# A change to a kernel

A Trainium2 kernel in raw Bass. Each change is traced through the code before it is run; then its result is given, and at the end why.

## The inputs

From the reference program:

~~~python
D_MODEL = 1024
BATCH = 1
SEQ = 512
DEPTH = 1
D_CONV = D_MODEL
CONV_WIDTH = 3
N_HEADS = 16
HEAD_DIM = 64
D_ATTN = N_HEADS * HEAD_DIM
ATTN_PATTERNS = ((128, 1), (512, 4), (2048, 16))
QB = 128
IN_COLS = 4 * D_CONV + 4 * D_ATTN + 2 * D_MODEL
EPS = 1e-6
NEG_INF = -1e30
FORCE_SCORE = 1e9
ROPE_THETA = 500000.0
Q_BLOCK = 128
A_HEADS = 8
A_KV_HEADS = 2
A_HEAD_DIM = 64
A_ROPE_DIM = A_HEAD_DIM // 4
CMP_LEN = 32
CMP_STRIDE = 16
CMP_HIDDEN = 256
SLC_LEN = 64
SLC_TOPK = 16
WINDOW = 512
A_WIDTH = A_HEADS * A_HEAD_DIM
A_KV_WIDTH = A_KV_HEADS * A_HEAD_DIM
B_HEADS = 8
Q_LORA = 256
KV_LORA = 128
B_NOPE = 64
B_ROPE = 32
B_V = 64
B_QK = B_NOPE + B_ROPE
B_WIDTH = B_HEADS * B_V
MIX_WIDTH = A_WIDTH + B_WIDTH
IN_SIZES = (A_WIDTH, A_KV_WIDTH, A_KV_WIDTH, A_KV_WIDTH, A_KV_WIDTH, A_KV_WIDTH, A_KV_WIDTH,
            3 * A_HEADS, Q_LORA, KV_LORA, B_ROPE)
IN_WIDTH = sum(IN_SIZES)
P_HEADS = 8
N_KEYS = 128
N_EXPERTS = N_KEYS * N_KEYS
P_KEY_DIM = 256
P_TOPK = 16
def setup_inputs(seed=0):
    out = dict(first_inputs(seed))
    for name, value in second_inputs(seed + 1).items():
        if name != "x":
            out[name + "_2"] = value
    return out
def setup_inputs(seed=0):
    import zlib
    import numpy as np
    out = dict(_drawn_inputs(seed))
    spreads = {}
    factors = {'norm_g': 3.433,
     'b_merge': 8.0,
     'norm1_gain_2': 3.031,
     'nsa_q_gain_2': 8.0,
     'nsa_kc_gain_2': 8.0,
     'nsa_ks_gain_2': 8.0,
     'nsa_kw_gain_2': 8.0,
     'mla_q_lora_gain_2': 5.789,
     'mla_kv_lora_gain_2': 5.125,
     'mla_q_gain_2': 6.065,
     'mla_k_gain_2': 5.643,
     'out_gain_a_2': 5.417,
     'out_gain_b_2': 5.332,
     'norm2_gain_2': 8.0,
     'peer_w_q_2': 5.375,
     'peer_sub_keys_2': 5.353,
     'peer_u_2': 5.925,
     'peer_v_2': 5.339}
    for name, (base, spread) in spreads.items():
        noise = np.random.default_rng([zlib.crc32(name.encode()), seed]).standard_normal(out[name].shape)
        drawn = base * np.exp(spread * noise) if base else spread * noise
        out[name] = __import__('jax').numpy.asarray(drawn.astype(out[name].dtype))
    for name, factor in factors.items():
        out[name] = (out[name] * factor).astype(out[name].dtype)
    return out
~~~

## The kernel

This version passes the check below. Parts that the changes do not touch are left out, as marked.

~~~python
from contextlib import ExitStack
import concourse.bass as bass
import numpy as np
# ... lines 4 to 9 stand in the diff
ACT = mybir.ActivationFunctionType
AX = mybir.AxisListType.X
P = 128
T = 512
TT = T // P
D = 1024
KC = D // P
EPS = 1e-6
NEG = -1e30
LOWEST = -3e38
J_A = 0
J_B = J_A + 64
J_C = J_B + 32
J_D = J_C + 8
J_E = J_D + 14
J_F = J_E + 8
J_U = J_F + 16
J_V = J_U + P
GROUPS = 16
GJ = 8
JOBS = J_V + GROUPS * GJ
U_FIRST = 4
U_TILE = 17
U_GATES = U_FIRST + TT * U_TILE
DT = T - P
U_REST = U_GATES + DT // 8
RING = 4
ROWS = 8
HI_AHEAD = 3
DOTS_GATES = 2
DOTS_REST = 1
DOTS_V = 1
V_HEAD = 3
V_WEIGHTS = GJ * V_HEAD + 1
QUADS = {32 + r * 86 // 31: r for r in range(32)}
SEEN_GATES = DOTS_GATES * DT // 8
SEEN_U = SEEN_GATES + DOTS_REST * (P - U_REST)
V_DOTS = (P - SEEN_U) // DOTS_V
AHEAD = 2
LATE = 3
N_CMP = 31
CMP_LEN = 32
CMP_STRIDE = 16
QOFF = [0, 128, 384, 768]
QW = [128, 256, 384, 512]
QALL = 1280
PAIR_STEPS = [[(0, 0), (1, 128)], [(2, 0)], [(3, 0)]]
PAIR_AT = [(0, 384), (384, 384), (768, 512)]
FIRST_BANK = [(4, 5), (6, 7), (4, 5)]
MASKED = [4, 6, 8]
SCALE_A = 64.0 ** -0.5
SCALE_B = 96.0 ** -0.5
CONST = {}
def _consts():
    parts, at = [], 0
    def put(name, a):
        nonlocal at
# ... lines 67 to 87 left out
    put("iota", np.tile(np.arange(P), (P, 1)))
# ... lines 89 to 130 left out
def two_layer_kernel(nc, tiles, x_t, consts, gains, alibi, positions, cmp_w1, cmp_w2, w_uq, w_ukv,
                     sub_keys, peer_u, peer_v, gates_dram, acts_dram, out, out_rows):
    ctx = ExitStack()
    with ctx:
        def sem(name):
            return ctx.enter_context(nc.semaphore(name))
        KB = 1024
        base = nc.sbuf_base if isinstance(nc.sbuf_base, int) else 0
        base = (base + 255) // 256 * 256
        def at(name, place, shape, dt=F32):
            return nc.alloc_sbuf_tensor_at(name, shape, dt, offset=base + int(place))
# ... lines 142 to 165 left out
        waited = cols("waited", 3)
# ... lines 167 to 188 left out
        R = (place + 63) // 64 * 64
# ... lines 190 to 198 left out
        prob = at("prob", A0 + 4 * ROW, [P, 2, QALL])
        bias = at("bias", A0 + 26 * KB, [P, 2, T])
        xc = at("xc", A0 + 30 * KB, [P, T])
        conv = at("conv", A0 + 32 * KB, [P, T])
        sgate = at("sgate", A0 + 34 * KB, [P, T])
        mg_hi = at("mg_hi", A0, [P, KC, T], F32R)
        mg_lo = at("mg_lo", A0 + 16 * KB, [P, KC, T], F32R)
        tg = at("tg", A0 + 32 * KB, [P, 2, T])
        sq = at("sq", R, [P, KC, T])
        sq2 = at("sq2", R + 16 * KB, [P, KC, T])
        hg = at("hg", R + 32 * KB, [P, KC, T])
        xn = at("xn", R + 52 * KB, [P, 2, T])
        diag = at("diag", R + 86 * KB, [P, 8, P])
        mean = at("mean", R + 48 * KB, [P, T])
        mend = at("mend", R + 50 * KB, [P, T])
        rrow = at("rrow", R + 86 * KB, [P, 2, T])
        w1s = at("w1s", R, [P, 2, CMP_LEN // 2, 256])
        cqr = at("cqr", R + 32 * KB, [P, 2, T])
        ckvr = at("ckvr", R + 36 * KB, [P, T])
        krg = at("krg", R + 38 * KB, [P, T])
        kvc = at("kvc", R + 52 * KB, [P, 2, 2, T])
        ksw = at("ksw", R + 44 * KB, [P, 2, T])
        vsw = at("vsw", R + 48 * KB, [P, 2, T])
        qh = at("qh", R + 52 * KB, [P, 4, T])
        sqq = at("sqq", R + 60 * KB, [P, 4, T])
        sqk = at("sqk", R + 68 * KB, [P, 2, T])
        sqc = at("sqc", R + 72 * KB, [P, 3, T])
        rope = at("rope", R + 78 * KB, [P, 4, T])
        pos_i = at("pos_i", R + 97.75 * KB, [P, T], I32)
        pos_f = at("pos_f", R + 99.75 * KB, [P, T])
        turns = at("turns", R + 94 * KB, [P, T])
        angle = at("angle", R + 90 * KB, [P, 2, T])
        angle_abs = at("angle_abs", R + 48 * KB, [P, 2, T])
        kp = at("kp", R + 90 * KB, [P, 2, CMP_LEN // 2, 2 * N_CMP])
        hid = at("hid", R + 72 * KB, [P, 4, 2 * N_CMP])
        hid_rows = at("hid_rows", R + 74 * KB, [P, 2, 256])
        vtb = at("vtb", R + 97.75 * KB, [P, 2, TT, P])
        rtmp = at("rtmp", R + 68 * KB, [P, 2, T])
        wuq = at("wuq", R, [P, 2, 8 * 96])
        wukv = at("wukv", R + 6 * KB, [P, 2, 8, 64])
        mv = at("mv", R + 10 * KB, [P, TT, T])
        sqb = at("sqb", R + 18 * KB, [P, 2, T])
        mq = at("mq", 64 * KB, [P, 8, T])
        mk = at("mk", 80 * KB, [P, 8, T])
        pair_prob = [[at(f"pair_prob{n}_{e}", R + a * KB, [P, QALL]) for e, a in enumerate(places)]
                     for n, places in enumerate([(18, 23), (28, 60), (65, 70), (0, 5)])]
        cprobT = at("cprobT", R + 76 * KB, [P, T])
        cmp_prob = cprob[:, :].rearrange("p (t e n) -> p t e n", t=TT, e=2)
        cmp_real = cmp_prob[:, :, :, 0:N_CMP]
        o_a = at("o_a", R + 33 * KB, [P, 4, T])
        o_b = at("o_b", R + 90 * KB, [P, 4, T])
        sqo = at("sqo", R + 78 * KB, [P, 4, T])
        pq = at("pq", R + 32 * KB, [P, TT, 16, P])
        sqf = at("sqf", R + 64 * KB, [P, 16, T])
        subk = at("subk", R + 16 * KB, [P, 16, P])
        ssb = at("ssb", R, [P, 16, P])
# ... lines 255 to 268 stand in the diff
        hot = at("hot", R + 64 * KB, [P, 16, 2, P])
        stage = at("stage", R, [P, 2, P, 32])
        rows = at("rows", R + 32 * KB, [P, ROWS, KC, P])
        wg = at("wg", R, [P, 2, DT // 32, GJ, 32])
        h_hi = [at("h_hi0", 64 * KB, [P, GJ, DT], F32R), at("h_hi1", R + 88 * KB, [P, GJ, DT], F32R)]
        h_lo = at("h_lo", R + 64 * KB, [P, 2, GJ, DT], F32R)
        hf = at("hf", R + 64 * KB, [P, 2, GJ, DT])
        gelu = at("gelu", R + 95.25 * KB, [P, 4, DT])
        spread = [at("spread0", R + 24 * KB, [P, 64 * 32]), at("spread1", 88 * KB, [P, 64 * 32])]
        xtok = at("xtok", 80 * KB, [P, KC, T])[:, :, 0:P]
        bank = [ctx.enter_context(nc.psum_tensor(f"bank{i}", [P, T], F32)) for i in range(8)]
        def k(name, rows=slice(0, P), cols=None):
            a, b = CONST[name]
            return con[rows, a:b] if cols is None else con[rows, a + cols.start:a + cols.stop]
        def g(name, j=0, rows=slice(0, P)):
            a = GAIN[name] + j
            return gain[rows, a:a + 1]
        ident, ones = k("ident"), k("ones")
        const_landed, x_landed = sem("const_landed"), [sem(f"x_landed{i}") for i in range(4)]
        raw_landed = [sem(f"raw_landed{i}") for i in range(RING)]
        hi_made = sem("hi_made")
        lo_made = sem("lo_made")
        job_done = sem("job_done")
        taken = [sem(f"taken{i}") for i in range(RING)]
        setup_done, halfb_made = sem("setup_done"), sem("halfb_made")
        sq_made, ssq_made, ms_made, rstd_made = (sem(s) for s in ("sq_made", "ssq_made", "ms_made", "rstd_made"))
        sums_made, roots_made, rrow_made = (sem(s) for s in ("sums_made", "roots_made", "rrow_made"))
        diag_made, row_made, normed, hi_act, lo_act = (sem(s) for s in ("diag_made", "row_made", "normed", "hi_act", "lo_act"))
        v_turned, vtok_copied = sem("v_turned"), sem("vtok_copied")
        bias_landed = [sem("bias_landed0"), sem("bias_landed1")]
        scores_made, scores_masked, negmax_made = sem("scores_made"), sem("scores_masked"), sem("negmax_made")
        probs_exp, inv_made, probs_scaled = sem("probs_exp"), sem("inv_made"), sem("probs_scaled")
        probs_turned, turned_copied, heads_mixed = sem("probs_turned"), sem("turned_copied"), sem("heads_mixed")
        conv_step, zc_tanh, za_tanh = sem("conv_step"), sem("zc_tanh"), sem("za_tanh")
        yc_made, ya_made, ychi_made, yahi_made, y_split = (sem(s) for s in ("yc_made", "ya_made", "ychi_made", "yahi_made", "y_split"))
        merged, mghi_made, mg_split = sem("merged"), sem("mghi_made"), sem("mg_split")
        hg_made = sem("hg_made")
        h0_step = sem("h0_step")
        acts_stored = [sem(f"acts_stored{i}") for i in range(RING)]
        stored = sem("stored")
        named = {}
        def S(name):
            if name not in named:
                named[name] = sem(name)
            return named[name]
        def make_hi(act, j):
            act.wait_ge(raw_landed[j.slot], (j.turn + 1) * 16)
            act.wait_ge(job_done, j.n + 1)
            act.activation(whi[:, j.slot, :], raw[:, j.slot, :], ACT.Copy).then_inc(hi_made, 1)
        def make_lo(dve, j):
            dve.wait_ge(hi_made, j.n + 1)
            dve.tensor_tensor(wlo[:, j.slot, :], raw[:, j.slot, :], whi[:, j.slot, :].bitcast(F32),
                              ALU.subtract).then_inc(lo_made, 1)
        def multiply(pe, j, hi, lo, before=None, chunks=range(KC), first=0):
            if chunks[0] == 0:
                pe.wait_ge(lo_made, j.n + 1 + RING)
# ... lines 325 to 346 left out
        half = [slice(0, 64), slice(64, P)]
        PAIRS = []
        for c in range(4):
            for b in range(2):
                PAIRS.append(dict(
                    q=[qh[half[e], c, :] for e in range(2)], k=[ksw[half[e], b, :] for e in range(2)],
                    v=[[vtb[:, b, kb, half[e]] for kb in range(TT)] for e in range(2)],
# ... lines 354 to 364 left out
        def pair_scores(pe, i, step):
# ... lines 366 to 376 left out
            if step == 0 and x["cmp"] is not None:
                for qt in range(TT):
                    for e in range(2):
                        last = pe.matmul(score_bank(i, step, e)[:, 384 + 32 * qt:384 + 32 * qt + N_CMP],
                                         x["q"][e][:, qt * P:(qt + 1) * P], kcr[half[e], :], start=True, stop=True)
# ... lines 382 to 400 left out
        def pair_mix(pe, i):
# ... lines 402 to 405 left out
            for qt in range(TT):
                for kb in range(qt + 1):
                    at_ = QOFF[qt] + kb * P
                    for e in range(2):
                        last = pe.matmul(bank[6][half[e], qt * P:(qt + 1) * P], x["v"][e][kb],
                                         pair_prob[i % 4][e][:, at_:at_ + P],
                                         start=(x["first"] and qt == 0), stop=(x["last"] and qt == TT - 1 and kb == qt))
            if x["cmp"] is not None:
                pe.wait_ge(S("c_copied"), x["cmp"] + 1)
                for e in range(2):
                    rows = slice(32 * e, 32 * e + N_CMP)
                    last = pe.matmul(bank[6][half[e], :], vcs[rows, half[e]], cprobT[rows, :], start=False, stop=True)
# ... lines 418 to 420 left out
        def turn_selection(pe, tt):
            pe.wait_ge(S("vals_step"), 3 * tt + 3)
            if tt:
                pe.wait_ge(S("sel_copied"), sel_copies(tt - 1))
                for n in range(3):
                    last = turn(pe, bank[4][:, n * P:(n + 1) * P], sel[:, n, :, :].rearrange("p h k -> p (h k)"), ident)
# ... lines 427 to 464 left out
        def _(pool):
# ... lines 466 to 477 left out
            def add_up(squares, before, chunk):
# ... lines 479 to 481 left out
                pool.tensor_tensor(squares[:, 0, :], squares[:, 0, :], squares[:, chunk, :], ALU.add)\
# ... lines 483 to 489 left out
            pool.dma_start(pos_i[:, :], positions.broadcast_to((P, T))).then_inc(S("pos_w2_landed"), 16)
# ... lines 491 to 560 left out
        def _(pe):
# ... lines 562 to 699 left out
            for kv in range(2):
                pe.wait_ge(S("hid_made"), kv + 1)
                for half in range(2):
                    last = turn(pe, bank[kv][:, 256 + 64 * half:256 + 64 * half + 2 * N_CMP],
                                        hid_rows[0:2 * N_CMP, kv, half * P:(half + 1) * P],
# ... lines 705 to 924 left out
        def _(act):
# ... lines 926 to 945 left out
            for kc in range(KC):
                act.wait_ge(normed, kc + 1)
                act.activation(act_hi[:, kc, :], hg[:, kc, :], ACT.Copy).then_inc(hi_act, 1)
# ... lines 949 to 954 left out
            def copy_turned(c, e):
                for step in range(3):
                    a, n = PAIR_AT[step]
                    act.wait_ge(probs_turned, c * 6 + 3 * e + step + 1)
                    act.activation(prob[:, e, a:a + n], bank[4 + step][:, 0:n], ACT.Copy).then_inc(turned_copied, 1)
            with act.Fori(0, KC) as c:
# ... lines 961 to 965 left out
                act.activation(qT[:, :], bank[0][:, :], ACT.Copy).then_inc(taken[0], 1)
                make_hi(act, J(2).ahead())
                result_of(act, J(1))
                act.activation(kT[:, :], bank[1][:, :], ACT.Copy).then_inc(taken[1], 1)
                make_hi(act, J(3).ahead())
                result_of(act, J(2))
                act.activation(vT[:, :], bank[2][:, :], ACT.Copy).then_inc(taken[2], 1)
                make_hi(act, J(4).ahead())
                result_of(act, J(3))
                act.activation(xc[:, :], bank[3][:, :], ACT.Copy).then_inc(taken[3], 1)
                act.wait_ge(v_turned, c + 1)
                act.activation(vtok[:, :, :], bank[7][:, :].rearrange("p (t v) -> p t v", t=TT),
                               ACT.Copy).then_inc(vtok_copied, 1)
# ... lines 979 to 988 left out
                act.activation(yc_hi[:, bass.ds(c, 1), :], conv[:, :], ACT.Copy).then_inc(ychi_made, 1)
# ... lines 990 to 992 left out
                act.activation(ya_hi[:, bass.ds(c, 1), :], sgate[:, :], ACT.Copy).then_inc(yahi_made, 1)
            act.wait_ge(halfb_made, 1)
            with act.Fori(0, 4) as i:
                def J(m):
                    return Job(J_B + m, i, 8)
                for h in range(2):
# ... lines 999 to 1009 left out
                    act.activation(mg_hi[:, bass.ds(i * 2 + h, 1), :], m1[:, :], ACT.Copy,
                                   scale=0.5).then_inc(mghi_made, 1)
            for m in range(8):
# ... lines 1013 to 1016 left out
                act.activation(act_hi[:, m, :], xn[:, m % 2, :], ACT.Copy).then_inc(hi_act, 1)
# ... lines 1018 to 1026 left out
            def copy(dst, src, sm, scale=1.0):
                act.activation(dst, src, ACT.Copy, scale=scale).then_inc(sm, 1)
# ... lines 1029 to 1099 left out
            copy(mk[64:96, :, :], krg[64:96, :].unsqueeze(1).broadcast_to((32, 8, T)), S("kr_step"))
# ... lines 1101 to 1136 left out
                        pair_exp(i + 1, e)
                        if e and PAIRS[i + 1]["cmp"] is not None:
                            cmp_exp(PAIRS[i + 1]["cmp"])
                    if e == 0 and i >= 2:
                        pair_out(i - 2)
                    pair_copy(i, e)
                if PAIRS[i]["cmp"] is not None:
                    cmp_copy(PAIRS[i]["cmp"])
                if i == 9:
                    root(4, 0, 7, 512)
            pair_out(len(PAIRS) - 2)
            for c in range(4):
                act.wait_ge(normed, 2 * KC + c + 1)
                copy(act_hi[:, c, :], o_a[:, c, :], hi_act)
            pair_out(len(PAIRS) - 1)
            root(5, 1, 7, 512)
            for c in range(4, 8):
                act.wait_ge(normed, 2 * KC + c + 1)
                copy(act_hi[:, c, :], o_a[:, c, :] if c < 4 else o_b[:, c - 4, :], hi_act)
            for m in range(8):
                if m + RING < 8 + AHEAD:
                    make_hi(act, Job(J_E + m).ahead(RING))
                was_taken(act, Job(J_E + m))
                square(sq[:, m, :], res[:, m, :], sq_made)
            root(6, 0, 4, D)
            for c in range(8):
                act.wait_ge(normed, 3 * KC + c + 1)
                copy(act_hi[:, c, :], hg[:, c, :], hi_act)
            for m in range(16):
                j = Job(J_F + m)
                make_hi(act, j.ahead())
                result_of(act, j)
                copy(pq[:, :, m, :], bank[j.slot][:, :].rearrange("p (t q) -> p t q", t=TT), S("set_aside"))
                square(sqf[:, m, :], bank[j.slot][:, :], taken[j.slot])
            def activation_of(j, turn):
                act.wait_ge(acts_stored[(j.slot - J_U) % RING], turn * 16 + 16)
                result_of(act, j)
                act.activation(gelu[:, (j.slot - J_U) % RING, :], bank[j.slot][:, 0:DT],
                               ACT.Gelu_apprx_tanh).then_inc(taken[j.slot], 1)
            def u_job(n, ahead=AHEAD):
                j = Job(J_U + n)
                make_hi(act, j.ahead(ahead))
                activation_of(j, n // RING)
            def scale_routes(tt):
                act.wait_ge(S("routes_made"), tt + 1)
                if tt:
                    act.wait_ge(S("ssb_used"), tt)
                for h in range(8):
                    act.activation(ssb[:, 2 * h:2 * h + 2, :],
                                   bank[4 + h // 2][:, (h % 2) * 256:(h % 2) * 256 + 256].rearrange("p (a n) -> p a n", a=2),
                                   ACT.Copy, scale=rstd[:, tt * 8 + h:tt * 8 + h + 1]).then_inc(S("routes_scaled"), 1)
            def copy_selection(tt):
                act.wait_ge(S("sel_turned"), tt + 1)
                if tt == 0:
                    copy(idxT[:, :], bank[4][:, 0:P], S("sel_copied"))
                else:
# ... lines 1193 to 1198 stand in the diff
            for h in range(2):
                copy(xtok[:, 4 * h:4 * h + 4, :], bank[4 + h][:, :].rearrange("p (k d) -> p k d", k=4), S("x_step"))
            act.wait_ge(ssq_made, 3)
            u_job(0)
            u_job(1)
            act.wait_ge(rstd_made, 4)
            scale_routes(0)
            u_job(2)
            u_job(3)
            for tt in range(TT):
                for m in range(U_TILE):
                    u_job(U_FIRST + U_TILE * tt + m)
                    if m == 3 and tt:
# ... lines 1212 to 1217 stand in the diff
            copy_selection(TT - 1)
            act.sem_inc(S("gates_copied"), 4)
            act.sem_inc(S("gates_stored0"), 16)
            act.sem_inc(S("gates_stored1"), 16)
            act.wait_ge(S("sel_copied"), sel_copies(TT - 1))
            def weighted_hot(q):
                spots = [(gi, x) for gi in (2 * q, 2 * q + 1) for x in (2, 3)]
                for gi, x in spots:
                    t = 4 * gi + x
                    act.wait_ge(S("gates_made4"), gi + 1)
                    act.activation(hot[:, gi % 4 * 4 + x, 1, :], k("iota"), ACT.Abs, bias=selT[:, 3, t:t + 1])\
                        .then_inc(S("hot_apart"), 1)
                for at_, (gi, x) in enumerate(spots):
                    t = 4 * gi + x
                    act.wait_ge(S("hot_apart"), 4 * q + at_ + 1)
                    act.activation(hot[:, gi % 4 * 4 + x, 1, :], hot[:, gi % 4 * 4 + x, 1, :], ACT.Relu,
                                   scale=selT[:, 4, t:t + 1], bias=selT[:, 2, t:t + 1]).then_inc(S("hot2_made"), 1)
            weighted_hot(0)
            make_hi(act, Job(J_U + U_GATES).ahead())
            for q in range(DT // 8):
                u_job(U_GATES + q, HI_AHEAD)
                if q + 1 < DT // 8:
                    weighted_hot(q + 1)
                block, buf = q // 4, q // 4 % 2
                if q % 4 == 0:
                    act.wait_ge(S(f"gates_stored{buf}"), 16 * (block // 2 + 1))
                for gi in (2 * q, 2 * q + 1):
                    act.wait_ge(S("gates_made4"), gi + 5)
                    t = 4 * gi % 32
                    act.activation(stage[:, buf, :, t:t + 4],
                                   bank[4 + gi % 4][:, :].rearrange("p (t j) -> p j t", t=4),
                                   ACT.Copy).then_inc(S("gates_copied"), 1)
                if q % 4 == 3:
                    act.wait_ge(S("gates_copied"), 4 + 2 * q + 2)
                    act.dma_start(gates_dram[block:block + 1, :, :, :],
                                  stage[:, buf, :, :]).then_inc(S(f"gates_stored{buf}"), 16)
            for n in range(U_REST, P):
                u_job(n, HI_AHEAD)
            def weigh_hi(grp, m):
                if grp == 1 and m == 0:
                    for slot in range(RING):
                        act.wait_ge(acts_stored[slot], 16 * (P // RING + 1))
                act.wait_ge(S("gated"), grp * GJ + (m + 1))
                act.activation(h_hi[grp % 2][:, m, :], hf[:, grp % 2, m, :], ACT.Copy).then_inc(S("h_hi_made"), 1)
            for m in range(GJ):
                weigh_hi(0, m)
            mine = slice(DT, T)
            for grp in range(GROUPS):
                last = grp == GROUPS - 1
                for dc in range(KC):
                    jj = GJ * grp + dc
                    if not (last and dc + HI_AHEAD >= KC):
                        make_hi(act, Job(J_V + jj).ahead(HI_AHEAD))
                    if not last and dc >= LATE:
                        for m in range(GJ * (dc - LATE) // (KC - LATE), GJ * (dc - LATE + 1) // (KC - LATE)):
                            weigh_hi(grp + 1, m)
# ... lines 1274 to 1294 left out
        def _(dve):
# ... lines 1296 to 1302 left out
            def invert(n, slot):
# ... lines 1304 to 1310 left out
                dve.scalar_tensor_tensor(out=y, in0=mend[:, :], scalar=1.5, in1=y, op0=ALU.add, op1=ALU.mult)\
# ... lines 1312 to 1329 left out
            def mask_scores(c, step):
# ... lines 1331 to 1335 left out
                for e in range(2):
                    for qt, col in PAIR_STEPS[step]:
                        dve.tensor_tensor_reduce(out=prob[:, e, QOFF[qt]:QOFF[qt] + QW[qt]],
                                                 in0=bank[FIRST_BANK[step][e]][:, col:col + QW[qt]],
                                                 in1=bias[:, e, T - QW[qt]:T], scale=SCALE_A, scalar=LOWEST,
                                                 op0=ALU.add, op1=ALU.max,
# ... lines 1342 to 1354 left out
            with dve.Fori(0, KC) as c:
# ... lines 1356 to 1374 left out
                dve.scalar_tensor_tensor(out=conv[:, :], in0=prod[:, 1:T + 1], scalar=tap(1), in1=conv[:, :],
                                         op0=ALU.mult, op1=ALU.add).then_inc(conv_step, 1)
                dve.wait_ge(conv_step, c * 3 + 2)
                dve.scalar_tensor_tensor(out=conv[:, :], in0=prod[:, 0:T], scalar=tap(0), in1=conv[:, :],
                                         op0=ALU.mult, op1=ALU.add).then_inc(conv_step, 1)
# ... lines 1380 to 1386 left out
                dve.scalar_tensor_tensor(out=sgate[:, :], in0=sgate[:, :], scalar=1.0, in1=bank[2][:, :],
                                         op0=ALU.add, op1=ALU.mult).then_inc(taken[2], 1)
# ... lines 1389 to 1396 left out
                dve.scalar_tensor_tensor(out=sgate[:, :], in0=sgate[:, :], scalar=1.0, in1=bank[3][:, :],
                                         op0=ALU.add, op1=ALU.mult).then_inc(taken[3], 1)
# ... lines 1399 to 1405 left out
            with dve.Fori(0, 4) as i:
                def J(m):
                    return Job(J_B + m, i, 8)
                for h in range(2):
# ... lines 1410 to 1415 left out
                    dve.scalar_tensor_tensor(out=m1[:, :], in0=tg[:, 0, :], scalar=1.0, in1=bank[1][:, :],
                                             op0=ALU.add, op1=ALU.mult).then_inc(taken[1], 1)
# ... lines 1418 to 1421 left out
                    dve.scalar_tensor_tensor(out=tg[:, 1, :], in0=tg[:, 1, :], scalar=1.0, in1=bank[3][:, :],
                                             op0=ALU.add, op1=ALU.mult).then_inc(taken[3], 1)
                    was_taken(dve, J(4 * h + 3))
                    dve.tensor_tensor(m1[:, :], m1[:, :], tg[:, 1, :], ALU.add).then_inc(merged, 1)
# ... lines 1426 to 1429 left out
            for m in range(8):
# ... lines 1431 to 1433 left out
                dve.tensor_tensor(res[:, m, :], res[:, m, :], bank[j.slot][:, :], ALU.add).then_inc(taken[j.slot], 1)
# ... lines 1435 to 1443 left out
            dve.tensor_scalar(rrow[:, 1, :], bank[4][:, :], -0.5 * EPS / D, -0.5 * EPS * EPS, ALU.mult, ALU.add)\
                .then_inc(S("h1_made"), 1)
            dve.wait_ge(S("h1_made"), 1)
            dve.scalar_tensor_tensor(out=mean[:, :], in0=bank[5][:, :], scalar=-0.5 / D, in1=rrow[:, 1, :],
                                     op0=ALU.mult, op1=ALU.add).then_inc(S("means_made"), 1)
# ... lines 1449 to 1457 left out
            def angles(j):
# ... lines 1459 to 1467 left out
                dve.tensor_scalar(turns[:, :], angle[:, j, :], 1 / (2 * np.pi), MAGIC, ALU.mult, ALU.add).then_inc(v, 1)
                n += 1
                dve.wait_ge(v, n)
                dve.tensor_scalar(turns[:, :], turns[:, :], -MAGIC, None, ALU.add).then_inc(v, 1)
                n += 1
                for part in TWO_PI:
                    dve.wait_ge(v, n)
                    dve.scalar_tensor_tensor(out=angle[:, j, :], in0=turns[:, :], scalar=-part,
                                             in1=angle[:, j, :], op0=ALU.mult, op1=ALU.add).then_inc(v, 1)
# ... lines 1477 to 1494 left out
            for m in range(1, 14):
# ... lines 1496 to 1502 left out
                if m == 7:
                    dve.wait_ge(S("rope_made"), 6)
                    dve.wait_ge(S("shifted"), 32)
                    for kv in range(2):
                        for grp in range(2):
# ... lines 1508 to 1511 left out
                            pos = gain[:, at0:at0 + CMP_LEN // 2].unsqueeze(2).broadcast_to((P, CMP_LEN // 2, N_CMP))
                            dve.tensor_tensor(kp[:, kv, :, grp * N_CMP:(grp + 1) * N_CMP], src, pos, ALU.add)\
# ... lines 1514 to 1516 left out
            dve.tensor_scalar(gate[:, :], bank[6][:, 0:TT * 24], 0.5, 0.5, ALU.mult, ALU.add).then_inc(S("gates_turned"), 1)
# ... lines 1518 to 1522 left out
            for a, b, width in ((0, 12, 64), (12, 13, 256), (13, 14, 128)):
                dve.tensor_scalar(by_tile(ms[:, 0:64], a, b), by_tile(bank[7][:, 0:64], a, b), 1.0 / width, EPS,
                                  ALU.mult, ALU.add).then_inc(ms_made, 1)
            def small_newton(n):
# ... lines 1527 to 1533 left out
                dve.scalar_tensor_tensor(out=y, in0=t, scalar=1.5, in1=y, op0=ALU.add, op1=ALU.mult)\
# ... lines 1535 to 1556 left out
            def apply_rope(r_, x, rows=slice(0, P), table=0):
# ... lines 1558 to 1565 left out
                dve.tensor_tensor(x, x, tmp, ALU.add).then_inc(S("roped"), 1)
# ... lines 1567 to 1579 left out
            dve.tensor_scalar(ms[0:N_CMP, 0:2], bank[7][0:N_CMP, 96:98], 1.0 / 64, EPS, ALU.mult, ALU.add)\
# ... lines 1581 to 1598 left out
            dve.tensor_tensor(kcr[:, :], kcr[:, :], kc_tmp[:, :], ALU.add).then_inc(S("kc_step"), 1)
            r96 = slice(64, 96)
            for h in range(8):
                if h == 7:
                    dve.wait_ge(S("mla_sums_made"), 8)
                    dve.tensor_scalar(by_tile(ms[:, 0:64], 0, 8), by_tile(bank[6][:, 128:192], 0, 8), 1.0 / 96, EPS,
                                      ALU.mult, ALU.add).then_inc(ms_made, 1)
# ... lines 1606 to 1612 left out
            dve.tensor_scalar(by_tile(ms[:, 0:64], 8, 16), by_tile(bank[7][:, 128:192], 8, 16), 1.0 / 96, EPS,
                              ALU.mult, ALU.add).then_inc(ms_made, 1)
            causal, cmask = k("causal"), k("cmp_mask")
            def pair_mask(i, step):
# ... lines 1617 to 1621 left out
                for e in range(2):
                    for qt, col in PAIR_STEPS[step]:
                        n = pair_col(i, e, qt)
                        dve.tensor_tensor_reduce(out=pair_prob[i % 4][e][:, QOFF[qt]:QOFF[qt] + QW[qt]],
# ... lines 1626 to 1628 left out
                                                 op0=ALU.add, op1=ALU.max,
                                                 accum_out=mx[:, n:n + 1]).then_inc(S("p_masked"), 1)
                if step == 0 and x["cmp"] is not None:
# ... lines 1632 to 1634 left out
                    for e in range(2):
                        by = rq[:, :].rearrange("p (t h) -> p t h", t=TT)[:, :, h + e:h + e + 1]
                        dve.tensor_tensor(cmp_real[:, :, e, :],
                                          score_bank(i, step, e)[:, 384:512]
                                          .rearrange("p (t n) -> p t n", t=TT)[:, :, 0:N_CMP],
                                          by.broadcast_to((P, TT, N_CMP)), ALU.mult).then_inc(S("c_scaled_in"), 1)
# ... lines 1641 to 1649 left out
            def cmp_mask(c):
                n = 3 * c
                dve.wait_ge(S("c_scaled_in"), 2 * c + 2)
                dve.tensor_tensor(cmp_real, cmp_real, cmask.rearrange("p (t n) -> p t n", t=TT).unsqueeze(2)
                                  .broadcast_to((P, TT, 2, N_CMP)), ALU.add).then_inc(S("c_soft"), 1)
                dve.wait_ge(S("c_soft"), 4 * c + 1)
                dve.tensor_reduce(by_head(mx), cmp_real, AX, ALU.max).then_inc(S("c_soft"), 1)
                dve.wait_ge(S("c_soft"), 4 * c + 2)
                dve.tensor_tensor(cmp_real, cmp_real, by_head(mx).unsqueeze(3).broadcast_to((P, TT, 2, N_CMP)),
                                  ALU.subtract).then_inc(S("c_soft"), 1)
            def cmp_scale(c):
                step = S("c_step")
                dve.wait_ge(S("c_soft"), 4 * c + 4)
                dve.tensor_reduce(by_head(den), cmp_real, AX, ALU.add).then_inc(step, 1)
# ... lines 1664 to 1670 left out
                dve.tensor_tensor(cmp_real, cmp_real, by_head(factor).unsqueeze(3).broadcast_to((P, TT, 2, N_CMP)),
# ... lines 1672 to 1701 left out
                    by = factor
                for e in range(2):
                    for qt in range(TT):
                        s = slice(QOFF[qt], QOFF[qt] + QW[qt])
                        n = pair_col(i, e, qt)
                        dve.tensor_scalar(pair_prob[i % 4][e][:, s], pair_prob[i % 4][e][:, s], by[:, n:n + 1], None,
                                          ALU.mult).then_inc(S("p_scaled"), 1)
                if x["cmp"] is not None:
                    cmp_scale(x["cmp"])
            for step in range(3):
                pair_mask(1, step)
            for i in range(len(PAIRS)):
                pair_scale(i)
                if i + 2 < len(PAIRS):
                    for step in range(3):
                        pair_mask(i + 2, step)
                if i == 10:
                    invert(4, 0)
                if i == 11:
                    for c in range(4):
                        dve.scalar_tensor_tensor(out=o_a[:, c, :], in0=o_a[:, c, :], scalar=g("out", c),
                                                 in1=rrow[:, 0, :], op0=ALU.mult, op1=ALU.mult).then_inc(normed, 1)
            for c in range(4):
                make_act_lo(o_a[:, c, :], 2 * KC, c)
            invert(5, 1)
            split_activations(lambda kc: (o_b[:, kc - 4, :], o_b[:, kc - 4, :]), "out", 1, 2 * KC, 4, 4)
            for m in range(8):
                j = Job(J_E + m)
                result_of(dve, j)
                dve.tensor_tensor(res[:, m, :], res[:, m, :], bank[j.slot][:, :], ALU.add).then_inc(taken[j.slot], 1)
                if m + RING < 8 + AHEAD:
                    make_lo(dve, j.ahead(RING))
            def add_halves(h):
                was_taken(dve, Job(J_F + 2 * h + 1))
                was_taken(dve, Job(J_F + 2 * h))
                dve.tensor_tensor(sqf[:, 2 * h, :], sqf[:, 2 * h, :], sqf[:, 2 * h + 1, :], ALU.add)\
                    .then_inc(S("halves_added"), 1)
            invert(6, 0)
            split_activations(lambda kc: (res[:, kc, :], hg[:, kc, :]), "norm2", 0, 3 * KC)
            for m in range(16):
                make_lo(dve, Job(J_F + m).ahead())
                if m % 2 and m > 2:
                    add_halves((m - 3) // 2)
            def u_job(n):
                make_lo(dve, Job(J_U + n).ahead())
            add_halves(7)
            u_job(0)
            dve.wait_ge(ssq_made, 3)
            dve.tensor_scalar(ms[:, 0:32], bank[7][:, 0:32], 1.0 / 256, EPS, ALU.mult, ALU.add).then_inc(ms_made, 1)
            q = [0]
            step = S("route_step")
            def then(ins):
                q[0] += 1
                ins.then_inc(step, 1)
                dve.wait_ge(step, q[0])
            def mark(ins):
# ... lines 1758 to 1763 stand in the diff
                def beside(m):
                    u_job(U_FIRST + U_TILE * tt + m)
                for hc in range(16):
                    if hc % 2 == 0:
                        dve.wait_ge(S("routes_scaled"), 8 * tt + hc // 2 + 1)
                    mark(dve.max(v16[:, hc, 0:8], ssb[:, hc, :]))
                beside(0)
                dve.wait_ge(step, q[0])
                for hc in range(16):
                    mark(dve.match_replace(srep[:, hc, :], v16[:, hc, 0:8], ssb[:, hc, :], LOWEST))
                    mark(dve.max_index(i16[:, hc, 0:8], v16[:, hc, 0:8], ssb[:, hc, :]))
                    if hc in (5, 10):
                        beside(hc // 5)
                beside(3)
                dve.wait_ge(step, q[0])
                for hc in range(16):
                    mark(dve.max(v16[:, hc, 8:16], srep[:, hc, :]))
                beside(4)
                dve.wait_ge(step, q[0])
                for hc in range(16):
                    ins = dve.max_index(i16[:, hc, 8:16], v16[:, hc, 8:16], srep[:, hc, :])
                    if hc < 15:
                        mark(ins)
                    if hc == 7:
                        beside(5)
# ... lines 1789 to 1795 stand in the diff
                def flat(t, h):
                    return t[:, h, :, :].rearrange("p a b -> p (a b)")
                beside(7)
                for h in range(8):
                    mark(dve.max(vals[:, h, 0:8], flat(cand, h)))
                dve.wait_ge(step, q[0])
                beside(8)
                for h in range(8):
                    mark(dve.match_replace(flat(crep, h), vals[:, h, 0:8], flat(cand, h), LOWEST))
                    mark(dve.max_index(vci[:, h, 0:8], vals[:, h, 0:8], flat(cand, h)))
                    if h == 3:
                        beside(9)
                beside(10)
                dve.wait_ge(step, q[0])
                for h in range(8):
                    mark(dve.max(vals[:, h, 8:16], flat(crep, h)))
                beside(11)
                dve.wait_ge(step, q[0])
                if tt:
                    dve.wait_ge(S("sel_turned"), tt)
                dve.tensor_tensor(sel[:, 2, :, :], vals[:, :, :], vals[:, :, 0:1].broadcast_to((P, 8, 16)), ALU.subtract)\
                    .then_inc(S("vals_step"), 1)
                for h in range(8):
                    mark(dve.max_index(vci[:, h, 8:16], vals[:, h, 8:16], flat(crep, h)))
                beside(12)
                dve.wait_ge(step, q[0])
# ... lines 1822 to 1840 stand in the diff
                weights = sel[:, 2, :, :]
                if tt == 0:
                    weights = w0[:, :].rearrange("p (h k) -> p h k", h=8)
                    then(dve.scalar_tensor_tensor(out=idxf[:, :], in0=sel[:, 0, :, :].rearrange("p h k -> p (h k)"),
                                                  scalar=float(P), in1=sel[:, 1, :, :].rearrange("p h k -> p (h k)"),
                                                  op0=ALU.mult, op1=ALU.add))
                    dve.tensor_copy(idxU[:, :], idxf[:, :]).then_inc(S("idx_made"), 1)
                dve.tensor_tensor(weights, sel[:, 2, :, :], vsum[:, 1, :].unsqueeze(2).broadcast_to((P, 8, 16)),
                                  ALU.mult).then_inc(S("vals_step"), 1)
                beside(16)
            def dot(n):
                dve.wait_ge(S(f"row_landed{n % ROWS}"), 16 * (n // ROWS + 1))
                dve.tensor_tensor_reduce(out=rows[:, n % ROWS, :, :], in0=rows[:, n % ROWS, :, :], in1=xtok, scale=1.0,
                                         scalar=0.0, op0=ALU.mult, op1=ALU.add, accum_out=udot[:, n:n + 1])\
                    .then_inc(S("dotted"), 1)
            seen = 0
            dve.wait_ge(S("sel_copied"), sel_copies(TT - 1))
            dve.wait_ge(S("x_step"), 3)
            dve.tensor_copy(idxV[:, :], idxT[:, :]).then_inc(S("idx_made"), 1)
            for q in range(DT // 8):
                for gi in (2 * q, 2 * q + 1):
                    if gi % 2:
                        make_lo(dve, Job(J_U + U_GATES + q).ahead())
                    dve.wait_ge(S("gates_made4"), gi + 1)
                    t, slot = 4 * gi, gi % 4 * 4
                    for x in range(2):
                        dve.tensor_scalar(hot[:, slot + x, 1, :], iota, selT[:, 1, t + x:t + x + 1],
                                          selT[:, 2, t + x:t + x + 1], ALU.is_equal, ALU.mult)
                    dve.tensor_tensor(hot[:, slot:slot + 4, 0, :], iota.unsqueeze(1).broadcast_to((P, 4, P)),
                                      selT[:, 0, t:t + 4].unsqueeze(2).broadcast_to((P, 4, P)),
                                      ALU.is_equal).then_inc(S("hot_made"), 1)
                for _ in range(DOTS_GATES):
                    dot(seen)
                    seen += 1
            for n in range(U_REST, P):
                make_lo(dve, Job(J_U + n).ahead())
                for _ in range(DOTS_REST):
                    dot(seen)
                    seen += 1
            def weigh(grp, m):
                by_block = hf[:, grp % 2, m, :].rearrange("p (b t) -> p b t", t=32)
                dve.tensor_tensor(by_block, by_block, wg[:, grp % 2, :, m, :], ALU.mult).then_inc(S("gated"), 1)
            def weigh_lo(grp, m):
                dve.wait_ge(S("h_hi_made"), grp * GJ + (m + 1))
                dve.tensor_tensor(h_lo[:, grp % 2, m, :], hf[:, grp % 2, m, :], h_hi[grp % 2][:, m, :].bitcast(F32),
                                  ALU.subtract).then_inc(S("h_split"), 1)
            def group_landed(grp):
                dve.wait_ge(S(f"wg_landed{grp % 2}"), 16 * (grp // 2 + 1))
                dve.wait_ge(S(f"hf_landed{grp % 2}"), 16 * (grp // 2 + 1))
            group_landed(0)
            for m in range(GJ):
                weigh(0, m)
            for m in range(GJ):
                weigh_lo(0, m)
            for grp in range(GROUPS):
                last = grp == GROUPS - 1
                for dc in range(KC):
# ... lines 1898 to 1914 left out
                    if grp in (V_HEAD - 1, GROUPS - 1):
                        result_of(dve, Job(J_V + jj))
                        dve.tensor_tensor(res[:, dc, P:T], res[:, dc, P:T], bank[dc][:, 0:DT], ALU.add)\
# ... lines 1918 to 1996 left out
~~~

## The check

Each version is built for the chip and then run in the instruction-level simulator with its race detector on. The run must end, and the outputs must be finite and agree with the reference within bounds. A version can fail by a data race, a semaphore race, a deadlock, NaN or inf, wrong values, a read of memory that it has not written, or a refusal by the build. The simulator fills memory that was never written with NaN and refuses most reads of bytes that still belong to an earlier tile.

## Change 1, to the kernel above

~~~diff
--- before.py
+++ after.py
@@ -4,6 +4,7 @@
 from concourse import mybir
 F32 = mybir.dt.float32
 F32R = mybir.dt.float32r
+BF16 = mybir.dt.bfloat16
 I32 = mybir.dt.int32
 U32 = mybir.dt.uint32
 ALU = mybir.AluOpType
@@ -255,14 +256,16 @@
         srep = at("srep", R + 8 * KB, [P, 16, P])
         cand = at("cand", R + 24 * KB, [P, 8, 16, 16])
         crep = at("crep", R + 64 * KB, [P, 8, 16, 16])
-        eq = at("eq", R + 72 * KB, [P, 8, 16, 16])
+        eq = at("eq", R + 72 * KB, [P, 16, 16, 16], BF16)
+        counts = at("counts", R + 101.25 * KB, [P, 16, 16], BF16)
+        i_wide = [at("i_wide0", R + 32 * KB, [P, 16, 16, 16], BF16), at("i_wide1", R + 16 * KB, [P, 16, 16, 16], BF16)]
         v16 = at("v16", R + 80 * KB, [P, 16, 16])
         i16 = at("i16", R + 81 * KB, [P, 16, 16], U32)
         i16f = at("i16f", R + 82 * KB, [P, 16, 16])
         vals = at("vals", R + 83 * KB, [P, 8, 16])
         vci = at("vci", R + 83.5 * KB, [P, 8, 16], U32)
         ca = at("ca", R + 84 * KB, [P, 2, 8, 16], U32)
-        caf = at("caf", R + 85 * KB, [P, 2, 8, 16])
+        caf = at("caf", R + 85 * KB, [P, 2, 8, 16], BF16)
         sel = at("sel", R + 86 * KB, [P, 3, 8, 16])
         selT = at("selT", R + 87.5 * KB, [P, 5, DT])
         vsum = at("vsum", R + 95 * KB, [P, 2, 8])
@@ -1193,6 +1196,11 @@
                     to = slice((tt - 1) * P, tt * P)
                     copy(selT[:, 0:3, to], bank[4][:, 0:3 * P].rearrange("p (n t) -> p n t", n=3), S("sel_copied"))
                     copy(selT[:, 3:5, to], bank[4][:, P:3 * P].rearrange("p (n t) -> p n t", n=2), S("sel_copied"), -1.0)
+            def widen(tt, half):
+                act.wait_ge(S("i16_made"), tt + 1)
+                ii = i16f[:, :, :].rearrange("p (h a) k -> p h a k", a=2)[:, :, half, :]
+                act.activation(i_wide[tt // 2][:, 8 * half:8 * half + 8, :, :],
+                               ii.unsqueeze(3).broadcast_to((P, 8, 16, 16)), ACT.Copy).then_inc(S("i_widened"), 1)
             for slot in range(RING):
                 act.sem_inc(acts_stored[slot], 16)
             act.wait_ge(S("x_step"), 1)
@@ -1212,6 +1220,8 @@
                         copy_selection(tt - 1)
                     if m == 7 and tt + 1 < TT:
                         scale_routes(tt + 1)
+                    if m in (8, 9):
+                        widen(tt, m - 8)
                     if m == 11:
                         act.wait_ge(S("vals_step"), 3 * tt + 1)
                         act.activation(sel[:, 2, :, :], sel[:, 2, :, :], ACT.Exp).then_inc(S("vals_step"), 1)
@@ -1758,6 +1768,8 @@
                 q[0] += 1
                 ins.then_inc(step, 1)
             iota = k("iota")
+            dve.tensor_copy(counts[:, :, :], iota[:, 0:16].unsqueeze(2).broadcast_to((P, 16, 16)))\
+                .then_inc(S("i16_counts"), 1)
             for n in range(1, U_FIRST):
                 u_job(n)
             for tt in range(TT):
@@ -1789,7 +1801,9 @@
                 ins.then_inc(S("ssb_used"), 1)
                 beside(6)
                 dve.wait_ge(S("ssb_used"), tt + 1)
-                mark(dve.tensor_copy(i16f[:, :, :], i16[:, :, :]))
+                if tt:
+                    dve.wait_ge(S("i_widened"), 2 * tt)
+                dve.tensor_copy(i16f[:, :, :], i16[:, :, :]).then_inc(S("i16_made"), 1)
                 vv = v16[:, :, :].rearrange("p (h a) k -> p h a k", a=2)
                 then(dve.tensor_tensor(cand[:, :, :, :], vv[:, :, 0, :].unsqueeze(3).broadcast_to((P, 8, 16, 16)),
                                        vv[:, :, 1, :].unsqueeze(2).broadcast_to((P, 8, 16, 16)), ALU.add))
@@ -1822,19 +1836,20 @@
                 mark(dve.tensor_scalar(ca[:, 0, :, :], vci[:, :, :], 4, None, ALU.logical_shift_right))
                 then(dve.tensor_scalar(ca[:, 1, :, :], vci[:, :, :], 15, None, ALU.bitwise_and))
                 then(dve.tensor_copy(caf[:, :, :, :], ca[:, :, :, :]))
-                for half in range(2):
-                    then(dve.tensor_tensor(eq[:, :, :, :].rearrange("p h k a -> p (h k) a"),
-                                           iota[:, 0:16].unsqueeze(1).broadcast_to((P, P, 16)),
-                                           caf[:, half, :, :].rearrange("p h k -> p (h k)").unsqueeze(2).broadcast_to((P, P, 16)),
-                                           ALU.is_equal))
-                    beside(13 + 2 * half)
-                    ii = i16f[:, :, :].rearrange("p (h a) k -> p h a k", a=2)[:, :, half, :]
-                    then(dve.tensor_tensor(eq[:, :, :, :], eq[:, :, :, :],
-                                           ii.unsqueeze(2).broadcast_to((P, 8, 16, 16)), ALU.mult))
-                    then(dve.tensor_reduce(sel[:, half, :, :].rearrange("p h k -> p (h k)"),
-                                           eq[:, :, :, :].rearrange("p h k a -> p (h k) a"), AX, ALU.add))
-                    if half == 0:
-                        beside(14)
+                if tt == 0:
+                    dve.wait_ge(S("i16_counts"), 1)
+                then(dve.tensor_tensor(eq[:, :, :, :],
+                                       caf[:, :, :, :].rearrange("p a h k -> p (a h) k").unsqueeze(2).broadcast_to((P, 16, 16, 16)),
+                                       counts[:, :, :].unsqueeze(1).broadcast_to((P, 16, 16, 16)), ALU.is_equal))
+                beside(13)
+                dve.wait_ge(S("i_widened"), 2 * tt + 2)
+                then(dve.tensor_tensor(eq[:, :, :, :], eq[:, :, :, :], i_wide[tt // 2][:, :, :, :], ALU.mult))
+                beside(14)
+                for n in (8, 4, 2):
+                    then(dve.tensor_tensor(eq[:, :, 0:n, :], eq[:, :, 0:n, :], eq[:, :, n:2 * n, :], ALU.add))
+                then(dve.tensor_tensor(sel[:, 0:2, :, :].rearrange("p a h k -> p (a h) k"), eq[:, :, 0, :], eq[:, :, 1, :],
+                                       ALU.add))
+                beside(15)
                 dve.wait_ge(S("vals_step"), 3 * tt + 2)
                 then(dve.tensor_reduce(vsum[:, 0, :], sel[:, 2, :, :], AX, ALU.add))
                 then(dve.reciprocal(vsum[:, 1, :], vsum[:, 0, :]))
~~~

### Trace

1. Hunks in order.
 - Header: adds `BF16`.
 - Buffers: `eq` becomes [P,16,16,16] bf16 at R+72 KB. `counts` is new at R+101.25 KB, `i_wide0` at R+32 KB, `i_wide1` at R+16 KB. `caf` becomes bf16.
 - ACT: `widen(tt, half)` waits on `i16_made`, reads `i16f`, writes `i_wide[tt // 2]` and increments `i_widened`. It is called at m 8 and 9.
 - DVE before the tiles: writes `counts`, increments `i16_counts`.
 - DVE at `i16f`: `mark` goes, a wait on `i_widened` 2*tt comes, and the increment moves to `i16_made`.
 - DVE selection: two rounds of compare, multiply and reduce become one compare, one multiply, three adds in place and one add into `sel[:, 0:2]`.

2. Byte ranges. `eq`: 4096 × 2 = 8192 B, R+72..80, as before, ending where `v16` starts. `caf`: 256 × 2 = 512 B inside its old 1 KB. `counts`: 512 B, R+101.25..101.75. `gelu` is 4 × 384 × 4 = 6144 B from R+95.25, ending exactly at 101.25. `vtb` (4 KB from 97.75) and `pos_f` both reach 101.75, so the arena does not grow. Each `i_wide` is 8192 B: R+32..40 and R+16..24.

3. Does `counts` hit live data? `vtb` is read by attention mixes on PE. DVE passes `ssq_made` 3, which PE raises long after those mixes, before writing `counts`. `pos_f` belongs to the rope tables, earlier still. No printed later buffer reaches 101.25 while the tiles run: `h_hi1` ends at R+100.

4. Does `i_wide0` (tiles 0, 1) destroy `pq`? `pq` is [P,4,16,128] from R+32, 8 KB per token tile, so the overlap is exactly `pq[:, 0]`. Its readers are the routes of tile 0. ACT ran `scale_routes(0)`, with `act.wait_ge(S("routes_made"), tt + 1)`, before any tile, and at tt=0, m=7 it waits for `routes_made` 2. The first widen is at m=8. The exact PE read of `pq` is left out, but its copy is laid out per tile, and routes are counted per tile.

5. Does `i_wide1` (tiles 2, 3) destroy `subk`, also R+16..24? It needs all four routes finished. At tt=2, m=7, `scale_routes(3)` waits `routes_made` 4; widen(2, 0) follows at m=8 on the same engine. Using R+16 already at tile 0 would have collided; the index `tt // 2` avoids that. `srep` ends at 16, `cand` starts at 24.

6. Do the gathers into `rows` (eight 4 KB slots from R+32) meet `i_wide0`? Slots 0 and 1 cover it. The gather can need only `idxU`, made at the end of tile 0, and its waits are in left-out pool lines. What bounds it: slots 6 and 7 lie on `pq[:, 3]`, so the set as a whole needs `routes_made` 4.
 When is that? Bank 4 is shared: ACT copies `turn_selection(1)` at tt=2, m=3, and scales routes 3 at m=7. Routes 3 put earlier in bank 4 would have to be scaled before the turn could be written, while ACT asks for the turn first. So routes 3 follow that turn, which waits `vals_step` 6. DVE's last read of `i_wide0` (multiply of tile 1, closed by `then`) precedes that increment. A gather gated on all routes is thus ordered. Gating slot 0 on less is not visible; this remains open.

7. Does `stage` buffer 1 (R+16..32) meet `i_wide1`? ACT writes it after `sel_copied` for tile 3, which follows `vals_step` 12, hence after DVE's last multiply. Ordered.

8. Semaphore counts. `i16_made`: 1, 2, 3, 4 from DVE alone; widen waits tt+1. `i_widened`: two per tile from ACT alone; DVE's multiply waits 2, 4, 6, 8.
 Overwriting `i16f` at tt=1 needs the reads of tile 0 done: `wait_ge(S("i_widened"), 2 * tt)` = 2 closes it. Overwriting `i_wide0` at tt=1: ACT waits `i16_made` 2, and DVE raises that only after the tile-0 multiply passed its own `then` wait. For tt=3 over tt=2 the argument is equal.

9. The removed `mark` and the removed waits. The `then` on `cand` used to cover the `i16f` copy as well; its only reader is now ACT behind `i16_made`. The reuse of `i16` in the next tile is covered by the chain copy, `i16_made`, `i_widened` 2tt+2. `q` and `step` drop together, since `mark` raised both. `counts` is read after `i16_counts` 1, waited at tt=0, and never rewritten.

10. Deadlock at tt=0. DVE raises `i16_made` between beside(6) and beside(7). ACT's u_job(8) issues hi for two jobs ahead before it widens, and its result needs lo work that DVE does at beside(6). DVE's beside(8) and beside(9) wait for hi made at the start of ACT's u_job(8) and (9). DVE's new wait for 2 stands after beside(13); ACT must be past m=9 by then. At m=11 ACT waits `vals_step` 3tt+1, raised after beside(11), ahead of the new wait. The beside order stays 13, 14, 15, 16. No cycle, and later tiles repeat it with offsets.

11. Are the values right? `counts[a, k]` = iota[a]. `caf` as (a h) k, broadcast in dimension 2, gives eq[ah, a', k] = (caf[ah, k] == a'). Widen puts i16f[2h+half, a'] at [8*half+h, a', k]. The row order (half, h) matches `sel[:, 0:2]` flattened. Example: half 1, h 3, k 5, choice 9: row 11, plane 9 keeps i16f[7, 9]. The adds 8, 4, 2 fold planes 15..2 into 0 and 1, and the last adds those. One term is nonzero, so sums are exact.
 Bf16 holds integers to 256 and the indices stop at 127; choices stop at 15.

12. Each in-place add reads planes n..2n and writes 0..n, with in0 equal to out, and each is waited. Operands have at most three free dimensions, as `cand` has. All is in SBUF, so the PSUM word rule is not touched; the Trainium skill has the Vector engine compute in fp32 inside, so u32 to bf16 and bf16 to fp32 are plain conversions. No reduction runs in bf16. Both inputs start at partition 0.

13. Three more semaphores come; the total cannot be counted from the printed lines.

14. Weighing: no fault follows from the printed code. The riskiest new access is ACT's write of `i_wide`; `routes_made` in `scale_routes` closes it towards `pq` and `subk`, and the `vals_step` 6 chain towards `rows`, if the gathers wait for all routes. The forecast is a pass, with a data race on `rows` as the residue.

Verdict before the run: it passes the check (chance of passing: 84 in 100).

### Result

The version passed the check. It also gave the right result on a Trainium2 chip.

## Why change 1 passed

A near version failed with a data race:

~~~text
RaceCondition: Single-core race (core 0)
WRITE(i_wide0_155) without proper synchronization with prior op WRITE(rows_169) that updates row_landed0 to 16, but this WRITE only waited on row_landed0 >= 0. The prior op is SDMA packets on SWDGE queue 0 (qPoolDynamic) engines 0,1,2,3,4,5,6,7,8,9,10,11,12,13,14,15 (#26 on engine 0).
Prior Instruction I-443 :  PL DMACopy out=[dt.float32@rows_169_set:[[8192, 128], [1, 1024]]] in=[dt.float32@peer_u_set:[[1024, 16384], [1, 1024]], dt.uint32@idxU_75_set:[[128, 128], [1, 1]], R[Pool_last_index_441]] queue=qPoolDynamic mode=Copy oob_is_err=True cce_op=AluOpType.bypass single_packet=False ant_dge_precooked=False  update:S[row_landed0]+=16
[cut]
~~~

From that version to this one:

~~~diff
--- before.py
+++ after.py
@@ -1200,5 +1200,5 @@
                 act.wait_ge(S("i16_made"), tt + 1)
                 ii = i16f[:, :, :].rearrange("p (h a) k -> p h a k", a=2)[:, :, half, :]
-                act.activation(i_wide[tt // 3][:, 8 * half:8 * half + 8, :, :],
+                act.activation(i_wide[tt // 2][:, 8 * half:8 * half + 8, :, :],
                                ii.unsqueeze(3).broadcast_to((P, 8, 16, 16)), ACT.Copy).then_inc(S("i_widened"), 1)
             for slot in range(RING):
@@ -1844,5 +1844,5 @@
                 beside(13)
                 dve.wait_ge(S("i_widened"), 2 * tt + 2)
-                then(dve.tensor_tensor(eq[:, :, :, :], eq[:, :, :, :], i_wide[tt // 3][:, :, :, :], ALU.mult))
+                then(dve.tensor_tensor(eq[:, :, :, :], eq[:, :, :, :], i_wide[tt // 2][:, :, :, :], ALU.mult))
                 beside(14)
                 for n in (8, 4, 2):
~~~

The easiest place to break is the shared memory at R+32 KB. `i_wide0` takes 8192 bytes there, which are `rows` slots 0 and 1 (4096 bytes each) and `pq[:, 0]`. The line that keeps it right is the buffer choice `i_wide[tt // 2]`, in `widen` and in the DVE multiply: tiles 0 and 1 use `i_wide0`, tiles 2 and 3 use `i_wide1` at R+16 KB.

The near version had `tt // 3`, so tile 2 still wrote `i_wide0`. Its message names that write against I-443, a Pool gather through `idxU` into `rows`, which updates `row_landed0` to 16. The ACT write had waited only on `row_landed0 >= 0`. The tile is not named; tile 2 is likely, as the only one whose buffer differs.

With `tt // 2`, the last access to `i_wide0` is the multiply of tile 1. Its `then` wait precedes `vals_step` 6, which `turn_selection(1)` awaits. That turn shares bank 4 with the routes of tile 3, and ACT takes it at m=3 of tile 2, before `scale_routes(3)` at m=7. A gather released by the last routes is therefore ordered. That release is likely; the Pool lines are left out. `i_wide1` lies over `subk`, which is free once `routes_made` reaches 4.

The trace in hindsight. The forecast was right. Step 6 decided it: it set `rows` against `i_wide0` and found the chain through bank 4 and `vals_step` 6, and the near version's race is on exactly that pair. Steps 4 and 6 rested on left-out PE and Pool lines, for the read of `pq` and the gate of the gathers; step 3 also took PE's raise of `ssq_made` from unseen lines. The pass settles, for the checker, the open doubt of step 6 on the slot 0 gate, and the build settles the semaphore total of step 13. The trace tested tile 2 only on `i_wide1`, over `subk`, and did not say that keeping tile 2 on `i_wide0` would race.

To carry over. When a new scratch buffer is laid over a later DMA landing area and reused across loop trips, find the last trip that touches it and check that a wait orders the first DMA after that trip; here one more tile on the same buffer was a race.
